# A change to a kernel

A Trainium2 kernel in raw Bass. Each change is traced through the code before it is run; then its result is given, and at the end why.

## The inputs

From the reference program:

~~~python
D_MODEL = 1024
BATCH = 1
SEQ = 1024
DEPTH = 2
HEAD_DIM = 64
ROPE_THETA = 10000.0
RMS_EPS = 1e-6
MIX_HALF = D_MODEL // 2
A_HEADS = MIX_HALF // HEAD_DIM
A_KV_HEADS = 2
IDX_HEADS = 8
IDX_DIM = 64
DSA_TOPK = 256
Q_BLOCK = 128
B_HEAD_DIM = 128
B_HEADS = MIX_HALF // B_HEAD_DIM
B_CHUNK = 64
C_WIDTH = MIX_HALF
C_BLOCKS = 8
C_BLOCK_W = C_WIDTH // C_BLOCKS
CONV_WIDTH = 4
RG_C = 8.0
D_HEADS = MIX_HALF // HEAD_DIM
D_KV_HEADS = 2
WINDOW = 128
MLP_HIDDEN = 4 * D_MODEL
N_EVEN = (DEPTH + 1) // 2
N_ODD = DEPTH // 2
EVEN_SPLITS = (A_HEADS * HEAD_DIM, A_KV_HEADS * HEAD_DIM, A_KV_HEADS * HEAD_DIM,
               IDX_HEADS * IDX_DIM, IDX_DIM, IDX_HEADS,
               MIX_HALF, MIX_HALF, MIX_HALF, MIX_HALF)
ODD_SPLITS = (C_WIDTH, C_WIDTH, D_HEADS * HEAD_DIM, D_KV_HEADS * HEAD_DIM, D_KV_HEADS * HEAD_DIM)
kernel_name = 'hybrid_dsa_hgrn2_rglru_swa_trunk'
~~~

The reference program's inputs, by name, type and shape:

~~~text
x: float32 [1, 1024, 1024]
positions: int32 [1, 1024]
norm_mix_g: float32 [2, 1024]
norm_mlp_g: float32 [2, 1024]
even_w_in: float32 [1, 1024, 3400]
even_w_out: float32 [1, 1024, 1024]
a_q_norm_g: float32 [1, 64]
a_k_norm_g: float32 [1, 64]
b_lb_logits: float32 [2, 512]
b_out_norm_g: float32 [1, 128]
odd_w_in: float32 [1, 1024, 1792]
odd_w_out: float32 [1, 1024, 1024]
c_conv_w: float32 [1, 4, 512]
c_conv_b: float32 [1, 512]
c_rgate_w: float32 [1, 8, 64, 64]
c_rgate_b: float32 [1, 512]
c_igate_w: float32 [1, 8, 64, 64]
c_igate_b: float32 [1, 512]
c_lambda: float32 [1, 512]
d_q_norm_g: float32 [1, 64]
d_k_norm_g: float32 [1, 64]
d_sinks: float32 [1, 8]
mlp_w_up: float32 [2, 1024, 4096]
mlp_w_down: float32 [2, 4096, 1024]
~~~

## The kernel

This version passes the check below. Parts that the changes do not touch are left out, as marked.

~~~python
from contextlib import ExitStack
import math
import numpy as np
import concourse.bass as bass
from concourse import mybir
ALU = mybir.AluOpType
ACT = mybir.ActivationFunctionType
AX_X = mybir.AxisListType.X
F32 = mybir.dt.float32
F32R = mybir.dt.float32r
BF16 = mybir.dt.bfloat16
# ... lines 12 to 17 stand in the diff
T = S // P
KC = D // P
HT = S // 2
HID = 4 * D
HD = 64
# ... lines 23 to 32 left out
R_GMIX, R_GMLP, R_CONVB, R_RB, R_IB, R_LAM, R_CONVW, R_LB, R_GB, R_AQ, R_AK, R_DQ, R_DK = (
    0, 16, 32, 36, 40, 44, 48, 64, 72, 73, 74, 75, 76)
N_ROWS = 77
class Count:
    def __init__(self, engine, semaphore):
        self.engine, self.semaphore, self.value = engine, semaphore, 0
    def mark(self, instruction):
        self.value += 1
        instruction.then_inc(self.semaphore, 1)
        return self.value
    def wait(self, value):
        if value > 0:
            self.engine.wait_ge(self.semaphore, value)
    def link(self, instruction):
        self.wait(self.mark(instruction))
def build(nc, a, inv_freq, out):
    with ExitStack() as ctx:
        base = (nc.sbuf_base + 31) // 32 * 32
        KB = 1024
        def at(name, off, shape, dt=F32):
            return nc.alloc_sbuf_tensor_at(name, shape, dt, offset=base + off)
        def sem(name):
            return ctx.enter_context(nc.semaphore(name))
        R_H, R_WH, R_WL, R_RAW, R_X, R_U, R_C = 0, 64 * KB, 96 * KB, 128 * KB, 136 * KB, 168 * KB, 200 * KB
# ... lines 57 to 62 left out
        x = at("x_res", R_X, [P, T, D])
        u_hi = at("u_hi", R_U, [P, MLP_GROUP, S], F32R)
        u_lo = at("u_lo", R_U + 16 * KB, [P, MLP_GROUP, S], F32R)
        co = [R_C]
# ... lines 67 to 72 left out
        lmask = at("lmask", co[0], [P, 7, P], I8)
        cbias = const("cbias", 256)
# ... lines 75 to 87 left out
        ang, kk, pf = (at(n, R_U + (4 + 4 * i) * KB, [P, S]) for i, n in enumerate(("ang", "kk", "pf")))
# ... lines 89 to 91 left out
        SCOFF = [0, 128]
        for q in range(2, T + 1):
            SCOFF.append(SCOFF[-1] + q * P)
        score = at("score", R_X, [P, SCOFF[T]])
        kT = at("kT", R_X + 18 * KB, [P, S])
        va = at("va", R_X + 22 * KB, [P, T, P])
        ikT = at("ikT", R_X + 26 * KB, [P, S])
        tmpB = at("tmpB", R_X + 26 * KB, [P, 2, HT])
        so = [R_X + 30 * KB]
        def small(name, cols, dt=F32):
            t = at(name, so[0], [P, cols], dt)
# ... lines 103 to 110 stand in the diff
        cosT = at("cosT", M1, [P, S])
        sinT = at("sinT", M1 + 4 * KB, [P, S])
        rl = at("rl", M1 + 8 * KB, [P, 2, HT])
        bT = at("bT", M1, [P, 4, S])
        qf = at("qf", M2, [P, 4, S])
        vtmp = at("vtmp", M2 + 12 * KB, [P, HT])
        xg = at("xg", M2, [P, 2, HT])
# ... lines 118 to 125 stand in the diff
        key_rms = [at("root0", M2 + 14 * KB, [P, HT]), at("root1", R_C, [P, HT])]
        iqL = at("iqL", R_U + 16 * KB, [P, 4, S], F32R)
        ikL = at("ikL", R_X + 26 * KB, [P, S], F32R)
        Lb = at("Lb", M2, [P, 4, 1024])
# ... lines 130 to 134 left out
        kv0 = at("kv0", R_X + 18 * KB, [P, 3 * S + HD], F32R)
# ... lines 136 to 138 left out
        vB = at("vB", R_X, [P, T, 512])
        sbg = at("sbg", R_X + 16 * KB, [P, 4, S])
        qh = at("qh", R_H + 16 * KB, [P, 4, S])
        bh = at("bh", R_H + 48 * KB, [P, 4, S])
        RING = 4
# ... lines 144 to 147 left out
        ek = at("ek", R_C, [P, 512])
        qe = at("qe", R_C + 2 * KB, [P, 512])
        oc = at("oc", R_U, [P, 4, S])
        dqT = at("dqT", R_U + 16 * KB, [P, 4, S])
        aa, th, ii, rc = (at(n, R_U + (16 + 4 * i) * KB, [P, S]) for i, n in enumerate(("aa", "th", "ii", "rc")))
# ... lines 153 to 163 left out
        kH1 = at("kH1", R_C, [P, S], F32R)
        kL1 = at("kL1", M2 + 12 * KB, [P, S], F32R)
        kv1 = at("kv1", R_U, [P, HD + 2 * S + HD], F32R)
        vL1, vH1 = (kv1[:, HD + i * S:HD + (i + 1) * S].rearrange("p (t c) -> p t c", t=T) for i in (0, 1))
        vL1w, vH1w = (kv1[:, i * S:(i + 1) * S + 2 * HD] for i in (0, 1))
        PTLd = at("PTLd", R_U + 9 * KB, [P, 2, 512], F32R)
# ... lines 170 to 175 stand in the diff
        w0 = a["even_w_in"][0].rearrange("(k p) c -> p k c", p=P)
        w1 = a["odd_w_in"][0].rearrange("(k p) c -> p k c", p=P)
        def cols(w, c):
            return [(slice(0, P), w[:, :, c:c + P])]
        def head_pair(w, c):
            return [(slice(0, HD), w[:, :, c:c + HD]), (slice(HD, P), w[:, :, c + 4 * HD:c + 5 * HD])]
        MIX0 = [("iq", j, cols(w0, I_Q + j * P)) for j in range(4)]
        MIX0 += [("ik", 0, cols(w0, I_K))]
        MIX0 += [("aq", j, head_pair(w0, A_Q + j * HD)) for j in range(4)]
# ... lines 185 to 221 left out
        raw_landed = [sem("raw_landed0"), sem("raw_landed1")]
        w_hi_ready, w_ready = sem("w_hi_ready"), sem("w_ready")
        x_landed = [sem(f"x_landed{t}") for t in range(T)]
        own_act, own_dve, own_pool = sem("own_act"), sem("own_dve"), sem("own_pool")
# ... lines 226 to 238 stand in the diff
        iq_moved = [sem("iq_moved0"), sem("iq_moved1")]
        sg_saved = [sem("sg_saved0"), sem("sg_saved1")]
        att = [{n: sem(f"{n}{l}") for n in (
            "k_hi", "v_hi", "k_lo", "v_lo", "q_hi", "q_lo", "qk_done", "masked", "negm_ready", "p_ready", "p_scaled",
# ... lines 243 to 291 left out
            return (proj_done, H_MLP1 + 8 * i + 2 * j + 2) if j < 4 else (down_done, G_MLP1 + 16 * i + 16)
        SC_ITEMS = [(q, bk, h) for q in range(2, T) for bk in range((q * P + P + 511) // 512) for h in range(NH)]
        SC_FIRST, SC_HALVES = 12, 8
        SC_PER = -(-len(SC_ITEMS) // SC_HALVES)
        def sc_items(p):
# ... lines 297 to 302 stand in the diff
                   for g in range(0, len(kb), 2)] for l in range(2)]
        def groups_of(layer, m):
            return [i for i, g in enumerate(GROUPS[layer]) if g[0] == m]
        def groups_to(layer, m):
            return sum(g[0] < m for g in GROUPS[layer])
        def output_halves(layer, u):
            q, kv = divmod(u, 2)
            k0 = 4 * layer + 2 * kv
            for par in range(2):
                part = slice(par * HD, par * HD + HD)
                src = ps[part, 6 + kv, par * 2 * P:(par + 1) * 2 * P].rearrange("p (k c) -> p k c", k=2)
                yield part, (slice(k0, k0 + 2), slice(q * P, (q + 1) * P)), src
        @block.sync
        def _(sp):
# ... lines 317 to 323 left out
            for t in range(T):
                sp.dma_start(x[:, t, :], a["x"][0, t * P:(t + 1) * P, :]).then_inc(x_landed[t], 16)
                if t == 0:
                    sp.dma_start(gain0[:], a["norm_mix_g"][0:1, :].to_broadcast((P, D))).then_inc(gain_landed, 16)
# ... lines 328 to 344 left out
            for n, (_, _, pieces) in enumerate(MIX0):
# ... lines 346 to 369 left out
            for n, (_, _, pieces) in enumerate(MIX1):
                load_unit(U_MIX1 + n, pieces)
                if n == 1:
                    sp.wait_ge(gw_zero, 1)
                    for i, w in enumerate(("c_rgate_w", "c_igate_w")):
# ... lines 375 to 385 left out
        def _(pool):
            own = Count(pool, own_pool)
# ... lines 388 to 404 left out
            def split_low(n):
                k = slot_of(n)
                pool.wait_ge(w_hi_ready, n + 1)
                g.tensor_tensor(w_lo[:, k, :], w_raw[:, n % 2, :], w_hi[:, k, :].bitcast(F32),
                                ALU.subtract).then_inc(w_ready, 1)
# ... lines 410 to 412 left out
            def split_mlp(first, group0):
                with pool.Fori(0, MLP_ITERS) as i:
                    for j in range(8):
# ... lines 416 to 423 left out
                        g.tensor_tensor(w_lo[:, j, :], w_raw[:, n % 2, :], w_hi[:, j, :].bitcast(F32),
                                        ALU.subtract).then_inc(w_ready, 1)
# ... lines 426 to 438 left out
            for l in range(7):
                B = 1 << l
# ... lines 441 to 448 left out
            for n in range(7 * T):
# ... lines 450 to 452 left out
                keys = kf[:, :, tk].rearrange("p h (b j) -> p h b j", j=2 * B)
# ... lines 454 to 480 left out
            pool.wait_ge(v_turned, N_VALUES)
# ... lines 482 to 494 left out
        def _(act):
            own = Count(act, own_act)
# ... lines 497 to 524 left out
            s.activation(cT[:], ps[:, 7, 0:N_ROWS], ACT.Copy).then_inc(ct_ready, 1)
# ... lines 526 to 530 left out
            def rope_part(layer, kind, j, hf, p):
# ... lines 532 to 537 left out
                if gain is None:
                    s.activation(xg[:, r % 2, :], src, ACT.Copy).then_inc(proj_free, 1)
# ... lines 540 to 545 left out
            def key_root(layer, hf):
# ... lines 547 to 549 left out
                s.activation(key_rms[layer][:], ps[:, 5, :], ACT.Sqrt, scale=1.0 / HD, bias=epsc[:]).then_inc(sdk_ready, 1)
            def query_root(layer):
                act.wait_ge(sq_used, 10 * layer + 8)
                s.activation(rq[:], ps[:, 5, 0:64], ACT.Sqrt, scale=1.0 / HD, bias=epsc[:]).then_inc(sdq_ready, 1)
            def values_part(i, dst, p, buf):
                act.wait_ge(proj_done, p + 1)
                s.activation(buf, ps[:, p % 4, :], ACT.Copy).then_inc(proj_free, 1)
                act.wait_ge(v_turned, i + 1)
                s.activation(dst, ps[:, 5, :].rearrange("p (t c) -> p t c", t=4), ACT.Copy).then_inc(v_ready, 1)
            def attention(layer, Q, QH, K, KH, V, VH, L, PTH):
                A, R = att[layer], PTH.shape[1]
                def query_high(q):
                    if q >= 2:
                        act.wait_ge(A["qk_done"], 8 * (q - 1))
                    s.activation(QH[:, q % 2], Q[:, :, q * P:(q + 1) * P], ACT.Copy).then_inc(A["q_hi"], 1)
                def probabilities(n):
# ... lines 566 to 570 left out
                    bias = negm[:, n % 4:n % 4 + 1]
                    if layer == 1:
                        s.activation(es[:, n % 4:n % 4 + 1], sinkb[:, h:h + 1], ACT.Exp, bias=bias)
                    s.activation(L[:, n % 4, 0:w], L[:, n % 4, 0:w], ACT.Exp, bias=bias,
                                 accum_out=rows[:, n % 4:n % 4 + 1]).then_inc(A["p_ready"], 1)
                def turned_high(g):
# ... lines 577 to 583 left out
                    s.activation(PTH[:, g % R, 0:w], ps[:, 4 + g % 2, 0:w], ACT.Copy).then_inc(A["pt_hi"], 1)
                if layer == 0:
                    act.wait_ge(b_moved[2], 16)
                s.activation(KH[:], K[:], ACT.Copy).then_inc(A["k_hi"], 1)
# ... lines 588 to 590 left out
                if layer == 0:
                    act.wait_ge(sg_saved[0], 64)
                    act.wait_ge(sg_saved[1], 64)
                    act.wait_ge(vb_saved, 16 * 8)
                    s.activation(kv0[:, 3 * S:], iw[:], ACT.Copy).then_inc(iw_rounded, 1)
                s.activation(VH, V[:], ACT.Copy).then_inc(A["v_hi"], 1)
                for m in range(N_PAIRS + 2):
                    if layer == 0 and m % 4 == 0 and m // 4 + 2 < T:
                        i, w = m // 4, (m // 4 + 3) * P
                        if i == 0:
                            act.wait_ge(thr_ready, 1)
                        blk = score[:, SCOFF[i + 2]:SCOFF[i + 2] + w]
                        s.activation(blk, blk, ACT.Copy, scale=sfl[:, i:i + 1]).then_inc(signs_back, 1)
                    before = groups_of(layer, m - 1)
                    if m < N_PAIRS:
                        probabilities(2 * m)
                    for g in before[:1]:
# ... lines 608 to 610 left out
                    for g in before[1:]:
# ... lines 612 to 614 left out
                    if m % 2 == 1 and m >= 3:
                        u = (m - 3) // 2
                        act.wait_ge(A["pv_done"], groups_to(layer, 2 * u + 2))
                        for part, dst, src in output_halves(layer, u):
                            ins = s.activation(h_hi[part, dst[0], dst[1]], src, ACT.Copy)
# ... lines 620 to 633 left out
            def index_query_high(q):
                if q >= 4:
                    act.wait_ge(sc_done, max(n for n, i in enumerate(SC_ITEMS) if i[0] == q - 2) + 1)
                for par in range(2):
                    part = slice(par * HD, par * HD + HD)
                    s.activation(iqS[q % 2][part, par:8:2, :], iqT[part, :, q * P:(q + 1) * P], ACT.Copy) \
                        .then_inc(iq_hi, 1)
            def index_query_move(q):
                act.wait_ge(iq_lo, q - 1)
                for par in range(2):
                    part, other = slice(par * HD, par * HD + HD), slice((1 - par) * HD, (1 - par) * HD + HD)
                    act.dma_start(iqS[q % 2][other, par:8:2, :].bitcast(F32),
# ... lines 646 to 657 stand in the diff
                        act.wait_ge(rope_done, rope_index(0, "ik", 0, 1) + 1)
                        act.dma_start(ikT[HD:P, :], ikT[0:HD, :]).then_inc(ik_copied, 16)
                        index_query_high(2)
                        index_query_high(3)
                        act.wait_ge(ik_copied, 16)
                        s.activation(ikH[:], ikT[:], ACT.Copy).then_inc(ik_hi, 1)
                        index_query_move(2)
                        index_query_move(3)
                    for n in sc_items(p):
                        q, bk, h = SC_ITEMS[n]
                        w = min(512, (q + 1) * P - bk * 512)
                        act.wait_ge(sc_done, n + 1)
                        if n >= 2:
                            act.wait_ge(sc_added, n - 1)
                        s.activation(rl[:, n % 2, 0:w], ps[:, 6 + n % 2, 0:w], ACT.Relu).then_inc(sc_read, 1)
# ... lines 673 to 676 left out
                    if kind == "av":
                        act.wait_ge(sc_done, len(SC_ITEMS))
# ... lines 679 to 688 left out
                    if kind == "ik":
                        act.wait_ge(iw_turned, hf + 1)
                        s.activation(iw[:, 32 * hf:32 * hf + 32].rearrange("p (t c) -> p t c", t=4),
                                     ps[:, 6, :].rearrange("p (t c) -> p t c", t=4)[:, :, HD:HD + 8], ACT.Copy,
                                     scale=float(np.float32(HD ** -0.5) * np.float32(8 ** -0.5))) \
# ... lines 694 to 696 left out
            act.wait_ge(sc_added, len(SC_ITEMS))
# ... lines 698 to 700 left out
            for kind, j, _ in MIX0[11:]:
                if kind == "bi" and j == 0:
                    for i in range(4):
                        s.activation(bT[:, i, :], bT[:, i, :], ACT.Ln).then_inc(lf_ready, 1)
                    act.wait_ge(lf_ready, 4)
                for hf in range(2):
                    tk = slice(hf * HT, (hf + 1) * HT)
                    src = ps[:, p % 4, :]
                    if kind == "bi":
                        if nb >= 1:
                            act.wait_ge(vb_saved, 16 * nb)
# ... lines 712 to 714 left out
                        act.wait_ge(v_ready, nv)
                        act.dma_start(scr_v[:, 4 * hf:4 * hf + 4, j * P:(j + 1) * P],
                                      tmpB[:, 1, :].rearrange("p (t c) -> p t c", t=4)).then_inc(vb_saved, 16)
# ... lines 718 to 721 left out
                    if kind == "bf":
                        s.activation(kf[:, j, tk], src, ACT.Sigmoid).then_inc(proj_free, 1)
                        act.wait_ge(proj_free, p + 1)
                        own.link(s.activation(bT[:, j, tk], kf[:, j, tk], ACT.Identity, scale=oml[:, j:j + 1],
                                              bias=lb[:, j:j + 1]))
                        own.link(s.activation(kf[:, j, tk], bT[:, j, tk], ACT.Identity, scale=-1.0, bias=onec[:]))
                    if kind == "bg":
                        if j == 0 and hf == 0:
                            act.wait_ge(vb_saved, 16 * nb)
# ... lines 731 to 746 left out
            act.dma_start(vB[:], scr_v).then_inc(hb_landed, 16)
            act.dma_start(sbg[:], scr_g).then_inc(hb_landed, 16)
            for n in range(HG_SLOTS):
                c, l = divmod(n, 7)
                if c < T:
# ... lines 752 to 767 left out
                    if l == L_KL_COPY:
# ... lines 769 to 771 left out
                        s.activation(klT[:], ps[:, 4, :], ACT.Copy).then_inc(hg["klT"], 1)
# ... lines 773 to 784 left out
                if d is not None:
                    act.wait_ge(hg["o_full"], d + 1)
                    s.activation(h_hi[:, 4:8, d * P:(d + 1) * P], heads(vB[:, d, :]), ACT.Copy).then_inc(hg["o_hi"], 1)
# ... lines 788 to 796 left out
            def gates(j):
# ... lines 798 to 800 left out
                s.activation(rr[:], ps[:, 4:6, :].rearrange("p b c -> p (b c)"), ACT.Sigmoid,
                             bias=cT[:, R_RB + j:R_RB + j + 1]).then_inc(gate_read, 1)
                s.activation(ii[:], ps[:, 6:8, :].rearrange("p b c -> p (b c)"), ACT.Sigmoid,
                             bias=cT[:, R_IB + j:R_IB + j + 1]).then_inc(gate_read, 1)
# ... lines 805 to 811 left out
            for kind, j, _ in MIX1:
                for hf in range(2):
# ... lines 814 to 822 left out
                    elif kind == "cx":
# ... lines 824 to 826 left out
                        s.activation(xpad[:, 3 + hf * HT:3 + (hf + 1) * HT], src, ACT.Copy).then_inc(proj_free, 1)
# ... lines 828 to 842 left out
            for j in range(4):
                s.activation(h_hi[:, j, :], oc[:, j, :], ACT.Copy).then_inc(oc_hi, 1)
# ... lines 845 to 850 left out
        def _(dve):
            own = Count(dve, own_dve)
# ... lines 853 to 865 left out
            def norm_low(phase, t):
                for b in range(2):
                    dve.wait_ge(n_hi, 16 * phase + 2 * t + b + 1)
                    if phase == 0:
                        dst = slice(t * P, (t + 1) * P)
                        v.tensor_tensor(h_lo[:, 4 * b:4 * b + 4, dst],
                                        ps[:, (2 * t + b) % 4, :].rearrange("p (k c) -> p k c", k=4),
                                        h_hi[:, 4 * b:4 * b + 4, dst].bitcast(F32), ALU.subtract).then_inc(n_lo, 1)
# ... lines 874 to 882 left out
            def add_bank(g, i, t, hf, first_x=None):
# ... lines 884 to 887 left out
                v.tensor_tensor(dst, ps[:, 4 + g % 4, :], dst, ALU.add).then_inc(x_added, 1)
# ... lines 889 to 896 left out
            dve.wait_ge(gain_landed, 16)
# ... lines 898 to 916 left out
            v.tensor_scalar(kk[:], kk[:], -1.0, math.pi / 2, ALU.mult, ALU.add).then_inc(tables_arg, 2)
# ... lines 918 to 920 left out
            link(v.tensor_tensor(sm[:, 0:4], l0, sm[:, 12:16], ALU.subtract))
            link(v.tensor_tensor(sm[:, 4:8], l1, sm[:, 12:16], ALU.subtract))
# ... lines 923 to 925 left out
            link(v.tensor_tensor(sm[:, 4:8], sm[:, 0:4], sm[:, 4:8], ALU.add))
            link(v.reciprocal(sm[:, 4:8], sm[:, 4:8]))
            link(v.tensor_tensor(lb[:], sm[:, 0:4], sm[:, 4:8], ALU.mult))
            link(v.tensor_scalar(oml[:], lb[:], -1.0, 1.0, ALU.mult, ALU.add))
            link(v.tensor_scalar(sm[:, 12:16], sm[:, 8:12], 2.0, None, ALU.add))
# ... lines 931 to 933 left out
            link(v.tensor_scalar(sm[:, 20:24], sm[:, 8:12], 2.0 / 17, 2.0 / 15, ALU.mult, ALU.add))
            for k in (13, 11, 9, 7, 5, 3, 1):
                link(v.tensor_tensor(sm[:, 20:24], sm[:, 20:24], sm[:, 8:12], ALU.mult))
                link(v.tensor_scalar(sm[:, 20:24], sm[:, 20:24], 2.0 / k, None, ALU.add))
            link(v.tensor_tensor(sm[:, 20:24], sm[:, 20:24], sm[:, 12:16], ALU.mult))
            link(v.tensor_tensor(sm[:, 20:24], sm[:, 20:24], sm[:, 16:20], ALU.add))
            link(v.tensor_scalar(sp_pos[:], sm[:, 20:24], 8.0, None, ALU.mult))
            link(v.tensor_scalar(sp_neg[:], sm[:, 20:24], -8.0, None, ALU.mult))
            def rotate(layer, kind, j, hf):
                r = rope_index(layer, kind, j, hf)
                tk = slice(hf * HT, (hf + 1) * HT)
# ... lines 945 to 951 left out
                if kind in ("ak", "dk"):
                    link(v.tensor_tensor(t2[:, b, :], xg[:, b, :], t2[:, b, :], ALU.add))
# ... lines 954 to 957 left out
                else:
                    dst = {"iq": iqT, "aq": qT, "dq": dqT}[kind][:, j, tk] if kind != "ik" else ikT[:, tk]
                    v.tensor_tensor(dst, xg[:, b, :], t2[:, b, :], ALU.add).then_inc(rope_done, 1)
            def query_scale(layer):
                dve.wait_ge(sdq_ready, layer + 1)
                link(v.reciprocal(rq[:], rq[:]))
                link(v.tensor_scalar(rq[:], rq[:], float(HD ** -0.5), None, ALU.mult))
            dve.wait_ge(tables_ready, 2)
            dve.wait_ge(proj_done, 1)
            def index_query_low(q):
                part = slice(q * P, (q + 1) * P)
                dve.wait_ge(iq_hi, 2 * (q - 1))
                for par in range(2):
                    half = slice(par * HD, par * HD + HD)
                    ins = v.tensor_tensor(iqL[half, :, part], iqT[half, :, part],
                                          iqS[q % 2][half, par:8:2, :].bitcast(F32), ALU.subtract)
                ins.then_inc(iq_lo, 1)
            def add_scores(n):
                q, bk, h = SC_ITEMS[n]
                w = min(512, (q + 1) * P - bk * 512)
                dst = score[:, SCOFF[q] + bk * 512:SCOFF[q] + bk * 512 + w]
                dve.wait_ge(sc_read, n + 1)
                if h == 0:
                    v.tensor_scalar(dst, rl[:, n % 2, 0:w], iw[:, 8 * q:8 * q + 1], None, ALU.mult) \
                        .then_inc(sc_added, 1)
                else:
                    dve.wait_ge(sc_added, n)
                    v.scalar_tensor_tensor(out=dst, in0=rl[:, n % 2, 0:w], scalar=iw[:, 8 * q + h:8 * q + h + 1],
                                           in1=dst, op0=ALU.mult, op1=ALU.add).then_inc(sc_added, 1)
                if h == NH - 1 and (q * P) // 512 == bk:
                    dve.wait_ge(sc_added, n + 1)
                    diag = score[:, SCOFF[q] + q * P:SCOFF[q] + (q + 1) * P]
                    link(v.tensor_tensor(diag, diag, cbias[:, P:2 * P], ALU.add))
                if bk == 0 and h == 2 and 4 <= q + 1 < T:
# ... lines 992 to 1000 stand in the diff
                    dve.wait_ge(ik_hi, 1)
                    v.tensor_tensor(ikL[:], ikT[:], ikH[:].bitcast(F32), ALU.subtract).then_inc(ik_lo, 1)
                for n in sc_items(p + 1):
                    add_scores(n)
                rotate(0, kind, j, hf)
            query_scale(0)
            def block_of(q):
                return score[:, SCOFF[q]:SCOFF[q] + (q + 1) * P]
            NB = T - 2
            marks = [0, 0]
            def count(n, q, level, op, dst):
                w = (q + 1) * P
                own.wait(marks[n % 2])
                marks[n % 2] = own.mark(v.tensor_scalar(cdump[:, n % 2, 0:w], block_of(q), level, 0.0, op, ALU.add,
                                                        accum_out=dst))
                return marks[n % 2]
            nn = 0
            for q in range(2, T):
                m = count(nn, q, 0.0, ALU.is_ge, cnt[:, q - 2:q - 1])
                nn += 1
            own.wait(m)
            link(v.tensor_scalar(sfl[:, 0:NB], cnt[:, 0:NB], float(TOPK), None, ALU.is_ge))
            for q in range(2, T):
                n_keys = (q + 1) * P
                link(v.tensor_scalar(kth[:, q - 2:q - 1], sfl[:, q - 2:q - 1], float(2 * TOPK - n_keys - 1),
                                     float(n_keys - TOPK + 1), ALU.mult, ALU.add))
            link(v.tensor_scalar(sfl[:, 0:NB], sfl[:, 0:NB], 2.0, -1.0, ALU.mult, ALU.add))
# ... lines 1028 to 1035 stand in the diff
            dve.wait_ge(sc_read, len(SC_ITEMS))
            def candidate(group, taken, bit):
                own.wait(taken)
                g0, g1 = group
                link(v.tensor_scalar(tkc[:, g0:g1].bitcast(I32), tkb[:, g0:g1].bitcast(I32), 1 << bit, None,
                                     ALU.bitwise_or))
            def take(group):
# ... lines 1043 to 1064 stand in the diff
            def choose_keys(q, part):
                i = q - 2
                blk, w = block_of(q), (q + 1) * P
                eq = cdump[:, 0, 0:w]
                if part == 0:
                    dve.wait_ge(signs_back, i + 1)
                    own.wait(count(1, q, thr[:, i:i + 1], ALU.is_gt, cnt[:, i:i + 1]))
                    link(v.tensor_scalar(need[:, i:i + 1], cnt[:, i:i + 1], -1.0, float(TOPK), ALU.mult, ALU.add))
                    link(v.tensor_scalar(eq, blk, thr[:, i:i + 1], None, ALU.is_equal))
                if part == 1:
                    link(v.tensor_tensor_scan(pref[:, 0:w], onec[:].to_broadcast((P, w)), eq, 0.0, ALU.mult, ALU.add))
                if part == 2:
                    link(v.scalar_tensor_tensor(out=eq, in0=pref[:, 0:w], scalar=need[:, i:i + 1], in1=eq,
                                                op0=ALU.is_le, op1=ALU.mult))
                if part == 3:
                    link(v.scalar_tensor_tensor(out=blk, in0=blk, scalar=thr[:, i:i + 1], in1=eq,
                                                op0=ALU.is_gt, op1=ALU.add))
                    link(v.tensor_scalar(blk, blk, BIG, -BIG, ALU.mult, ALU.add))
                    diag = score[:, SCOFF[q] + q * P:SCOFF[q] + (q + 1) * P]
                    link(v.tensor_tensor(diag, diag, cbias[:, P:2 * P], ALU.add))
            def log_decay(i):
                h, c = i // T, i % T
                part = bh[:, h, c * P:(c + 1) * P]
                if c == 0:
                    dve.wait_ge(b_moved[h], 16)
                v.tensor_tensor_scan(part, onec[:].to_broadcast((P, P)), part, 0.0, ALU.mult, ALU.add) \
                    .then_inc(b_ready, 1)
            def attention(layer, Q, QH, QL, K, KH, KL, V, VH, VL, L, PTH, PTL, bias_of):
                A, R = att[layer], PTH.shape[1]
                nbank = [0]
                def query_low(q):
                    part = slice(q * P, (q + 1) * P)
                    dve.wait_ge(A["q_hi"], q + 1)
                    v.tensor_tensor(QL[:, :, part], Q[:, :, part], QH[:, q % 2].bitcast(F32), ALU.subtract) \
                        .then_inc(A["q_lo"], 1)
                def masked_logits(n):
# ... lines 1101 to 1112 left out
                    for bk in range((w + 511) // 512):
                        wb = min(512, w - bk * 512)
                        v.tensor_tensor_reduce(L[:, n % 4, bk * 512:bk * 512 + wb], ps[:, 2 * (n % 2) + bk, 0:wb],
                                               bias_of(q)[:, bk * 512:bk * 512 + wb], rq[:, c:c + 1], -3e38,
                                               ALU.add, ALU.max, mx[:, m0 + bk:m0 + bk + 1]) \
# ... lines 1118 to 1126 left out
                def scale(n):
                    q, h = A_ITEMS[n]
                    w = len(key_blocks(layer, q)) * P
                    c = slice(n % 4, n % 4 + 1)
# ... lines 1131 to 1133 left out
                    if layer == 1:
                        link(v.tensor_tensor(rows[:, c], rows[:, c], es[:, c], ALU.add))
# ... lines 1136 to 1138 left out
                def turned_low(g):
# ... lines 1140 to 1146 left out
                    v.tensor_tensor(PTL[:, g % R, 0:w], ps[:, 4 + g % 2, 0:w], PTH[:, g % R, 0:w].bitcast(F32),
                                    ALU.subtract).then_inc(A["pt_lo"], 1)
                dve.wait_ge(A["k_hi"], 1)
                v.tensor_tensor(KL, K[:], KH[:].bitcast(F32), ALU.subtract).then_inc(A["k_lo"], 1)
                query_low(0)
                dve.wait_ge(A["v_hi"], 1)
                v.tensor_tensor(VL, V[:], VH.bitcast(F32), ALU.subtract).then_inc(A["v_lo"], 1)
                for m in range(N_PAIRS + 2):
                    before = groups_of(layer, m - 1)
# ... lines 1156 to 1179 left out
            dve.wait_ge(b_ready, 4 * T)
            dve.wait_ge(att[0]["o_lo"], 2 * T)
            for n in range(HG_SLOTS):
                c, l = divmod(n, 7)
                if c < T:
# ... lines 1185 to 1190 left out
                    v.tensor_tensor(cl[:, n % RING, :].rearrange("p (h b j) -> p h b j", h=4, j=2 * B), bb, ref,
                                    ALU.subtract).then_inc(hg["diff"], 1)
                    if l == L_KL_ARG:
# ... lines 1194 to 1196 left out
                        v.tensor_tensor(heads(ek[:]), bh[:, :, tk], last, ALU.subtract).then_inc(hg["kl_arg"], 1)
                d = after_chunk(n, R_STATE)
                if d is not None:
# ... lines 1200 to 1214 left out
                    v.tensor_reduce(ss[:, 0:4], heads(ps[:, 7, :]), AX_X, ALU.add).then_inc(hg["o_ss"], 1)
# ... lines 1216 to 1235 left out
                if 0 <= c < T:
                    if l == 0:
# ... lines 1238 to 1243 left out
                        if c == 0:
                            dve.wait_ge(masks_ready, 7)
                            dve.wait_ge(hb_landed, 32)
# ... lines 1247 to 1315 left out
            for c in (0, HD + 2 * S):
                v.tensor_copy(kv1[:, c:c + HD], onec[:].to_broadcast((P, HD))).then_inc(blanks_ready, 1)
# ... lines 1318 to 1323 left out
        def _(pe):
# ... lines 1325 to 1420 left out
            def turn_values(i, p, buf, n_rope):
# ... lines 1422 to 1424 left out
                if i:
                    pe.wait_ge(v_ready, i)
                for t in range(4):
                    ins = t_.transpose(ps[:, 5, t * P:(t + 1) * P], buf[:, t * P:(t + 1) * P], ident[:])
                ins.then_inc(v_turned, 1)
            def attention(layer, QH, QL, KH, KL, VH, VL, L, PTH, PTL):
                A, R = att[layer], PTH.shape[1]
# ... lines 1432 to 1434 left out
                def logits(n):
# ... lines 1436 to 1438 left out
                    part = slice(h // 4 * HD, h // 4 * HD + HD)
# ... lines 1440 to 1460 left out
                def outputs(g):
# ... lines 1462 to 1465 left out
                    if g == 0:
                        pe.wait_ge(A["v_lo"], 1)
                        if layer == 1:
                            pe.wait_ge(blanks_ready, 2)
                        else:
                            pe.wait_ge(iw_rounded, 1)
# ... lines 1472 to 1514 left out
            for n, (kind, j, _) in enumerate(MIX0):
                for hf in range(2):
                    items = list(sc_items(p))
                    def scores(k):
                        for m in items[k * SC_PER // KC:(k + 1) * SC_PER // KC]:
# ... lines 1520 to 1526 left out
                            if m >= 2:
                                pe.wait_ge(sc_read, m - 1)
                            t_.matmul(ps[:, 6 + m % 2, 0:w], iqS[q % 2][:, h, :], ikH[:, ks], start=True, stop=False)
                            t_.matmul(ps[:, 6 + m % 2, 0:w], iqS[q % 2][:, h, :], ikL[:, ks], start=False, stop=True) \
                                .then_inc(sc_done, 1)
# ... lines 1532 to 1538 left out
            pe.wait_ge(v_ready, nv)
            pe.wait_ge(sc_read, len(SC_ITEMS))
# ... lines 1541 to 1545 left out
            for n in range(HG_SLOTS):
                c, l = divmod(n, 7)
                if c < T:
                    tk = slice(c * P, (c + 1) * P)
                    for i in ([8 * c] if l == 0 else []) + [8 * c + l + 1]:
# ... lines 1551 to 1554 left out
                        for h in range(4):
                            hs = slice(h * P, (h + 1) * P)
                            keys, queries = (cl[:, n % RING, hs],) * 2 if i % 8 else (kf[:, h, tk], qh[:, h, tk])
# ... lines 1558 to 1568 left out
                if d is not None:
# ... lines 1570 to 1574 left out
                    else:
                        pe.wait_ge(hb_landed, 32)
# ... lines 1577 to 1631 left out
            pe.wait_ge(v_ready, nv)
# ... lines 1633 to 1663 left out
~~~

## The check

Each version is built for the chip and then run in the instruction-level simulator with its race detector on. The run must end, and the outputs must be finite and agree with the reference within bounds. A version can fail by a data race, a semaphore race, a deadlock, NaN or inf, wrong values, a read of memory that it has not written, or a refusal by the build. The simulator fills memory that was never written with NaN and refuses most reads of bytes that still belong to an earlier tile.

## Change 1, to the kernel above

~~~diff
--- before.py
+++ after.py
@@ -12,6 +12,8 @@
 F16 = mybir.dt.float16
 I32 = mybir.dt.int32
 I8 = mybir.dt.int8
+I16 = mybir.dt.int16
+U16 = mybir.dt.uint16
 P = 128
 S = 1024
 D = 1024
@@ -103,8 +105,11 @@
             so[0] += cols * 4
             return t
         iw = small("iw", 64)
+        tkb_at = so[0] + 32
         tkc, tkb, cnt, kth, sfl, thr, need, keep = (
             small(n, 8, I32 if n == "keep" else F32) for n in ("tkc", "tkb", "cnt", "kth", "sfl", "thr", "need", "keep"))
+        tkb_lo16 = at("tkb_lo16", tkb_at, [P, 8, 2], U16)
+        tkb_hi16 = at("tkb_hi16", tkb_at, [P, 8, 2], I16)
         qT = at("qT", R_U, [P, 4, S])
         iqT = at("iqT", R_U + 16 * KB, [P, 4, S])
         kf = at("kf", R_U + 16 * KB, [P, 4, S])
@@ -118,8 +123,10 @@
         sq = at("sq", M2 + 4 * KB, [P, 2, HT])
         t2 = at("t2", M2 + 8 * KB, [P, 2, HT])
         cdump = at("cdump", R_C, [P, 2, 1024], BF16)
-        masks = {7: at("mask7", R_C, [P, 1024], BF16), 6: at("mask6", R_C + 2 * KB, [P, 896], BF16),
-                 5: at("mask5", R_X + 30 * KB + 512, [P, 768], BF16)}
+        score_lo16 = at("score_lo16", R_X, [P, SCOFF[T], 2], U16)
+        score_hi16 = at("score_hi16", R_X, [P, SCOFF[T], 2], I16)
+        low_keys = {7: at("low_keys7", R_C, [P, 1024], U16), 6: at("low_keys6", R_C + 2 * KB, [P, 896], U16),
+                    5: at("low_keys5", R_X + 30 * KB + 512, [P, 768], U16)}
         pref = at("pref", R_C + 2 * KB, [P, 1024], F16)
         iqS = [at("iqS0", M1 + 12 * KB, [P, 8, P], F32R), at("iqS1", R_X + 22 * KB, [P, 8, P], F32R)]
         ikH = at("ikH", R_C, [P, S], F32R)
@@ -170,6 +177,7 @@
         gw = at("gw", R_C, [P, 8, P])
         ub = at("ub", R_C, [P, 2, HT])
         ps = ctx.enter_context(nc.psum_tensor("ps", [P, 8, 512], F32))
+        signs = at("signs", R_X, [P, 1536], I8)
         scr_v = nc.dram_tensor("scr_v", (P, T, 512), F32, kind="Internal").ap()
         scr_g = nc.dram_tensor("scr_g", (P, 4, S), F32, kind="Internal").ap()
         scr_cs = nc.dram_tensor("scr_cs", (P, 2, S), F32, kind="Internal").ap()
@@ -226,13 +234,13 @@
         (const_landed, cs_saved, cs_landed, consts_built, tables_arg, tables_ready, ct_turned, ct_ready, small_arg,
          small_exp, n_sd, n_xn, n_turned, n_hi, n_lo, proj_done, proj_free, down_done, x_added, u_hi_ready, u_squared, u_ready,
          rot_done, rot_read, rope_done, sq_used, sdq_ready, sdk_ready, rq_ready, iw_turned, iw_ready, ik_copied,
-         v_turned, v_ready, sc_done, sc_read, sc_added, thr_ready, mask_ready, mask_counted, signs_back, gain_landed, iw_rounded, blanks_ready, vb_saved, lf_ready, b_ready, hb_landed,
+         v_turned, v_ready, sc_done, sc_read, sc_added, thr_ready, level_ready, level_counted, signs_back, gain_landed, iw_rounded, blanks_ready, vb_saved, lf_ready, b_ready, hb_landed,
          masks_ready, gw_zero, gw_landed, conv_done, gate_done, gate_read, a_ready, frac_ready, root_ready, oc_ready,
          oc_hi, oc_lo, out_saved) = (sem(n) for n in (
              "const_landed cs_saved cs_landed consts_built tables_arg tables_ready ct_turned ct_ready small_arg "
              "small_exp n_sd n_xn n_turned n_hi n_lo proj_done proj_free down_done x_added u_hi_ready u_squared u_ready "
              "rot_done rot_read rope_done sq_used sdq_ready sdk_ready rq_ready iw_turned iw_ready ik_copied "
-             "v_turned v_ready sc_done sc_read sc_added thr_ready mask_ready mask_counted signs_back gain_landed iw_rounded blanks_ready vb_saved lf_ready b_ready hb_landed "
+             "v_turned v_ready sc_done sc_read sc_added thr_ready level_ready level_counted signs_back gain_landed iw_rounded blanks_ready vb_saved lf_ready b_ready hb_landed "
              "masks_ready gw_zero gw_landed conv_done gate_done gate_read a_ready frac_ready root_ready oc_ready "
              "oc_hi oc_lo out_saved").split())
         ik_hi, ik_lo, iq_hi, iq_lo = (sem(n) for n in ("ik_hi", "ik_lo", "iq_hi", "iq_lo"))
@@ -297,6 +305,9 @@
             i = (p - SC_FIRST) * SC_PER
             return range(i, min(i + SC_PER, len(SC_ITEMS))) if 0 <= p - SC_FIRST < SC_HALVES else range(0)
         BIT_FIRST, BITS = SC_FIRST + SC_HALVES + 1, 31
+        HIGH_BITS, LOW_BITS = 15, 16
+        LEVELS = HIGH_BITS + 1 + LOW_BITS
+        LONG = range(5, T)
         def key_blocks(layer, q):
             return list(range(q + 1)) if layer == 0 else list(range(max(q - 1, 0), q + 1))
         GROUPS = [[(m, kb[g:g + 2], g) for m in range(N_PAIRS) for kb in [key_blocks(l, m // 4)]
@@ -646,12 +657,17 @@
                                   iqL[part, :, q * P:(q + 1) * P].bitcast(F32)) \
                         .then_inc(iq_moved[q % 2], 16)
             def count_masks(p):
-                if 0 <= p - BIT_FIRST < BITS:
-                    for i, q in enumerate(range(5, T)):
-                        n = 3 * (p - BIT_FIRST) + i
-                        act.wait_ge(mask_ready, n + 1)
-                        s.activation(masks[q][:], masks[q][:], ACT.Copy, accum_out=cnt[:, q - 2:q - 1]) \
-                            .then_inc(mask_counted, 1)
+                level = p - BIT_FIRST
+                if 0 <= level < LEVELS:
+                    act.wait_ge(level_ready, level + 1)
+                    for i, q in enumerate(reversed(LONG)):
+                        w = (q + 1) * P
+                        if level <= HIGH_BITS:
+                            keys = score_hi16[:, SCOFF[q]:SCOFF[q] + w, 1]
+                        else:
+                            keys = low_keys[q][:]
+                        s.activation(signs[:, 0:w], keys, ACT.Sign,
+                                     bias=tkc[:, q - 2:q - 1], accum_out=cnt[:, q - 2:q - 1]).then_inc(level_counted, 1)
             for kind, j, _ in MIX0[:11]:
                 for hf in range(2):
                     if p == SC_FIRST:
@@ -992,9 +1008,6 @@
                     index_query_low(q + 1)
             for p, (kind, j, hf) in enumerate(ROPE0):
                 if p + 1 == SC_FIRST:
-                    link(v.tensor_copy(score[:, 0:P], cbias[:, P:2 * P]))
-                    link(v.memset(score[:, P:2 * P], 0.0))
-                    link(v.tensor_copy(score[:, 2 * P:3 * P], cbias[:, P:2 * P]))
                     dve.wait_ge(iw_ready, 2)
                     index_query_low(2)
                     index_query_low(3)
@@ -1028,8 +1041,8 @@
             for q in range(2, T):
                 link(v.tensor_scalar(block_of(q), block_of(q), sfl[:, q - 2:q - 1], None, ALU.mult))
             link(v.memset(tkb[:], 0.0))
-            short, long_ = (0, 3), (3, NB)
-            taken_short = taken_long = own.value
+            short, lg = (0, 3), slice(3, NB)
+            taken_short = own.value
             dumps = {2: ps[:, 6, 0:384], 3: ps[:, 7, 0:512], 4: ps[:, 6:8, :].rearrange("p b c -> p (b c)")[:, 0:640]}
             before = {2: 4, 3: 4, 4: 3}
             dumped = {2: 0, 3: 0, 4: 0}
@@ -1043,22 +1056,54 @@
                 g0, g1 = group
                 link(v.tensor_tensor(keep[:, g0:g1], cnt[:, g0:g1], kth[:, g0:g1], ALU.is_ge))
                 return own.mark(v.copy_predicated(tkb[:, g0:g1], keep[:, g0:g1], tkc[:, g0:g1]))
-            own.wait(own.value)
-            for b in range(BITS):
-                candidate(long_, taken_long, BITS - 1 - b)
-                for i, q in enumerate(range(5, T)):
-                    v.tensor_scalar(masks[q][:], block_of(q), tkc[:, q - 2:q - 1], None, ALU.is_ge) \
-                        .then_inc(mask_ready, 1)
-                candidate(short, taken_short, BITS - 1 - b)
-                for q in range(2, 5):
-                    own.wait(dumped[before[q]])
-                    dumped[q] = own.mark(v.tensor_scalar(dumps[q], block_of(q), tkc[:, q - 2:q - 1], 0.0, ALU.is_ge,
-                                                         ALU.add, accum_out=cnt[:, q - 2:q - 1]))
-                own.wait(dumped[4])
-                taken_short = take(short)
-                dve.wait_ge(mask_counted, 3 * b + 3)
-                taken_long = take(long_)
-            own.wait(taken_long)
+            for q in LONG:
+                link(v.tensor_scalar(kth[:, q - 2:q - 1], kth[:, q - 2:q - 1], 2.0, -float((q + 1) * P),
+                                     ALU.mult, ALU.add))
+            v.memset(tkc[:, lg], 0.5 - 2.0 ** (HIGH_BITS - 1)).then_inc(level_ready, 1)
+            dve.wait_ge(level_ready, 1)
+            keepf = keep[:, lg].bitcast(F32)
+            for n in range(LEVELS):
+                if n < HIGH_BITS:
+                    bit, back = 2.0 ** (HIGH_BITS - 1 - n), 2.0 ** (HIGH_BITS - 2 - n)
+                    if n == HIGH_BITS - 1:
+                        back = 0.0
+                elif n > HIGH_BITS:
+                    bit, back = 2.0 ** (LEVELS - 1 - n), 2.0 ** (LEVELS - 2 - n)
+                    if n == LEVELS - 1:
+                        back = 1.0
+                if n != HIGH_BITS:
+                    link(v.tensor_scalar(tkb[:, lg], tkc[:, lg], back, None, ALU.add))
+                if n < BITS:
+                    candidate(short, taken_short, BITS - 1 - n)
+                    for q in range(2, 5):
+                        own.wait(dumped[before[q]])
+                        dumped[q] = own.mark(v.tensor_scalar(dumps[q], block_of(q), tkc[:, q - 2:q - 1], 0.0, ALU.is_ge,
+                                                             ALU.add, accum_out=cnt[:, q - 2:q - 1]))
+                    own.wait(dumped[4])
+                    taken_short = take(short)
+                dve.wait_ge(level_counted, 3 * n + 3)
+                if n != HIGH_BITS:
+                    link(v.tensor_tensor(keepf, cnt[:, lg], kth[:, lg], ALU.is_ge))
+                    v.scalar_tensor_tensor(out=tkc[:, lg], in0=keepf, scalar=-bit, in1=tkb[:, lg],
+                                           op0=ALU.mult, op1=ALU.add).then_inc(level_ready, 1)
+                    dve.wait_ge(level_ready, n + 2)
+                else:
+                    link(v.tensor_scalar(need[:, lg], tkc[:, lg], -1.0, -0.5, ALU.mult, ALU.add))
+                    for q in LONG:
+                        i = q - 2
+                        link(v.scalar_tensor_tensor(out=kth[:, i:i + 1], in0=kth[:, i:i + 1], scalar=-float((q + 1) * P),
+                                                    in1=cnt[:, i:i + 1], op0=ALU.add, op1=ALU.subtract))
+                        part = slice(SCOFF[q], SCOFF[q] + (q + 1) * P)
+                        link(v.scalar_tensor_tensor(out=low_keys[q][:], in0=score_hi16[:, part, 1], scalar=need[:, i:i + 1],
+                                                    in1=score_lo16[:, part, 0], op0=ALU.is_equal, op1=ALU.mult))
+                    v.memset(tkc[:, lg], 0.5 - 2.0 ** (LOW_BITS - 1)).then_inc(level_ready, 1)
+                    dve.wait_ge(level_ready, n + 2)
+            link(v.tensor_copy(score[:, 0:P], cbias[:, P:2 * P]))
+            link(v.memset(score[:, P:2 * P], 0.0))
+            link(v.tensor_copy(score[:, 2 * P:3 * P], cbias[:, P:2 * P]))
+            link(v.tensor_copy(tkb_hi16[:, lg, 1], need[:, lg]))
+            link(v.tensor_scalar(tkb_lo16[:, lg, 0], tkc[:, lg], -1.0, 0.5, ALU.mult, ALU.add))
+            own.wait(taken_short)
             link(v.tensor_tensor(thr[:, 0:NB], tkb[:, 0:NB], sfl[:, 0:NB], ALU.mult))
             v.memset(need[:], 0.0).then_inc(thr_ready, 1)
             dve.wait_ge(thr_ready, 1)
~~~

### Trace

1. The hunks in order.
- Imports: `I16`, `U16`.
- Smalls: `tkb_lo16` and `tkb_hi16` view the 32 bytes of `tkb`.
- R_X and R_C: `score_lo16`/`score_hi16` view `score`. `low_keys` 7/6/5 replace `masks` at the same offsets.
- `signs`: I8, 1536 bytes at R_X.
- Semaphores: `mask_ready`/`mask_counted` become `level_ready`/`level_counted`.
- Constants: HIGH_BITS 15, LOW_BITS 16, LEVELS 32, LONG = 5..7.
- ACT `count_masks`: three Sign activations per level, all written to `signs`, sums to `cnt`.
- DVE prologue: three writes of score columns 0..383 are removed, to return after the search.
- DVE search: new long path on `tkc`, `tkb`, `keep`, `kth`, `need`, `low_keys`.

2. Addresses. `SCOFF` runs 0, 128, 384, 768, 1280, 1920, 2688, 3584, 4608. `signs` covers bytes 0..1535, which is score columns 0..383, exactly blocks 0 and 1. The largest w is 1024 bytes. No counted block (q from 2) is touched. `low_keys5` begins at 30 KB + 512, after iw (256 bytes) and eight smalls of 32 bytes, and its 1536 bytes end at 32 KB. `tkb_at = so[0] + 32` skips `tkc` and lands on `tkb`. All of these fit.

3. Does anything need score columns 0..383 early? `block_of(q)` is read from q=2 on, and the bias for q=0 and 1 is used in attention. The three writes now follow `dve.wait_ge(level_counted, 3 * n + 3)` at n=31, i.e. 96, so they come after all ACT writes to `signs`, and before `thr_ready`. This closes.

4. High search arithmetic. `tkc` starts at 0.5 - 16384, so Sign(key + tkc) is +1 exactly for key >= 16384, and the sum is 2c - w. `kth` becomes 2k - w. At n=0 bit is 16384 and back is 8192: a kept bit moves tkc by -8192, a dropped one by +8192. At n=14 bit is 1 and back 0, so tkc ends at -0.5 - H either way. Level 15 counts keys above H. `need` = -tkc - 0.5 = H. Negative floats have negative I16 high halves and never pass a positive candidate.

5. Switch and low search. `kth` + (-w) - cnt gives 2(k - c_hi) - w. `low_keys` holds the low half where the high half equals H, else 0, and candidates are at least 1. At n=16 bit is 32768 and back 16384. At n=31 bit is 1 and back 1, so tkc = 0.5 - L. Then `tkb_lo16` gets L at index 0 and `tkb_hi16` gets H at index 1, the right little-endian halves. The values are exact in fp32.

6. Could the handshake stall? `level_ready` gets 1 from the memset and one more per level for 32 levels, 33 in all. ACT waits 1..32; DVE waits n+2, last 33. `level_counted` rises by 3 per level, DVE waits 3, 6, ..., 96. ACT needs level 31 at p = 21 + 31 = 52. The splits suggest 27 units of two halves, p up to 53, but the call sites of `count_masks` are left out. No printed line stalls.

7. Operand legality. ACT reads I16 at step 2 from a 2-byte-aligned address in SBUF and writes I8 to SBUF; the accumulator is fp32 in `cnt`. DVE's `scalar_tensor_tensor` mixes I16, U16 and an fp32 pointer scalar. The Trainium skill describes conversion to fp32 on load and element alignment only, and both hold. `keep[:, lg].bitcast(F32)` is 4-byte to 4-byte.

8. DVE ordering. The removed `own.wait(own.value)` stood before the masks that overlay `cdump`. The new `low_keys` writes come at n=15, after many `link` calls whose waits cover every earlier own mark. `tkc[:, lg]` is rewritten only after ACT's three counts of that level. `candidate(short)` writes columns 0..2 only. `need` is read under links before its memset. `taken_short` is waited for at the end. Closed.

9. ACT ordering on `signs`. In one level the loop is `for i, q in enumerate(reversed(LONG))`: q=7 writes bytes 0..1023, q=6 writes 0..895, q=5 writes 0..767. The only wait, `act.wait_ge(level_ready, level + 1)`, stands before the loop. Is anything between the three writes? Each has `.then_inc(level_counted, 1)`, but ACT never waits on `level_counted`. The old code wrote three separate buffers, `masks[q]`, so no pair overlapped there.

10. Across levels the pair is closed: level 1's q=7 waits level_ready 2, which DVE raises after level_counted 3. Level 15 to 16 is the same, 48 before 17. So the open pairs are q=7/q=6, q=7/q=5 and q=6/q=5 in every one of 32 levels.

11. Does queue order close them? The Trainium skill states that ScalarE's queue is strict FIFO, and also that back-to-back ACTIVATEs overlap by about 93 ns; FIFO issue is not a stated completion order. The kernel's own handling of unread dumps is telling. `count` waits `own.wait(marks[n % 2])` before rewriting a `cdump` half that nobody reads. The short search waits `own.wait(dumped[before[q]])` before rewriting PSUM banks 6 and 7, also unread. Both are same-engine write-after-write pairs given a semaphore on a hot path. `signs` is the same kind of dump without it. Descending width keeps each write inside the last one but orders nothing.

12. Weighing. Arithmetic, addresses, counts and cross-engine order hold. The remaining fault is the repeated, unordered overwrite of `signs` by ACT, met at level 0 between q=7 and q=6 on every schedule. The values would still be right, since `signs` is never read. The forecast is that the race detector reports a data race there. The doubt is whether it accepts two writes in order from one engine; if so, the version should pass.

Verdict before the run: it fails with a data race (chance of passing: 39 in 100).

### Result

The version read memory that it had not written, or went out of bounds.

~~~text
RuntimeError: Attempt to read data for sbuf tensor score_hi16_119 (id: 76) accessed memory that's potentially conflicting with
  - score_89 (line 55, 
~~~

## Trying a fix

The message says that a read named by `score_hi16_119` met bytes held by `score_89`; the rest of the list is cut. Change 1 allocates `score_hi16` at R_X with `at`, as a second tensor over `score`. Every block from q=2 was last written as `score`, and no line writes through `score_hi16`. The first such read is likely level 0 of `count_masks`. `score_lo16` meets the same refusal at level 15. The slip also runs backwards: `tkb_hi16` and `tkb_lo16` write bytes that the `thr` product reads as `tkb`. The repair gives half-word access under the owning tensor: all four names become bitcast views. Step 9's unordered `signs` writes lie behind this stop, so ACT also waits for its previous count.

~~~diff
--- before.py
+++ after.py
@@ -106,9 +106,8 @@
             return t
         iw = small("iw", 64)
-        tkb_at = so[0] + 32
         tkc, tkb, cnt, kth, sfl, thr, need, keep = (
             small(n, 8, I32 if n == "keep" else F32) for n in ("tkc", "tkb", "cnt", "kth", "sfl", "thr", "need", "keep"))
-        tkb_lo16 = at("tkb_lo16", tkb_at, [P, 8, 2], U16)
-        tkb_hi16 = at("tkb_hi16", tkb_at, [P, 8, 2], I16)
+        tkb_lo16 = tkb[:].bitcast(U16).rearrange("p (c h) -> p c h", h=2)
+        tkb_hi16 = tkb[:].bitcast(I16).rearrange("p (c h) -> p c h", h=2)
         qT = at("qT", R_U, [P, 4, S])
         iqT = at("iqT", R_U + 16 * KB, [P, 4, S])
@@ -124,6 +123,6 @@
         t2 = at("t2", M2 + 8 * KB, [P, 2, HT])
         cdump = at("cdump", R_C, [P, 2, 1024], BF16)
-        score_lo16 = at("score_lo16", R_X, [P, SCOFF[T], 2], U16)
-        score_hi16 = at("score_hi16", R_X, [P, SCOFF[T], 2], I16)
+        score_lo16 = score[:].bitcast(U16).rearrange("p (c h) -> p c h", h=2)
+        score_hi16 = score[:].bitcast(I16).rearrange("p (c h) -> p c h", h=2)
         low_keys = {7: at("low_keys7", R_C, [P, 1024], U16), 6: at("low_keys6", R_C + 2 * KB, [P, 896], U16),
                     5: at("low_keys5", R_X + 30 * KB + 512, [P, 768], U16)}
@@ -662,4 +661,6 @@
                     act.wait_ge(level_ready, level + 1)
                     for i, q in enumerate(reversed(LONG)):
+                        if i:
+                            act.wait_ge(level_counted, 3 * level + i)
                         w = (q + 1) * P
                         if level <= HIGH_BITS:
~~~

Reads and writes of the halves now carry the names `score` and `tkb`, so the owner of the bytes matches. The added waits, 3 * level + 1 and + 2, are reached by ACT's own earlier counts and cannot stall. The main risk is the bitcast: printed ones keep four bytes, while these need the last dimension to double. The mixed-type switch at level 15 has not been shown to run either. The evidence favours a pass moderately. Chance of passing: 66 in 100.

The patched version passed the check.

The pass confirms that resizing bitcasts of `score` and `tkb` are accepted, and that the whole patched version runs; it was not run on a chip. For the half-word reads and writes the bytes and order are unchanged, so those hunks only settle ownership: they quiet the check and leave what the kernel does there as it was. The two waits per level do add order between ACT's counts. Whether they were needed, and whether the `tkb` hunk was, no run tested alone.

## Why change 1 failed

The rule is the printed check's: most reads are refused when their bytes still belong to another tensor, and each `at(...)` call allocates one. Before the change, the long blocks' `masks` were written and counted under their own names and `score` was read as `score`, so no alias read arose. For this read only the checker objects: address, element size and step match the passing form, and `level_ready` orders it after DVE's linked writes.

The trace in hindsight. Step 1 called `tkb_lo16` and `tkb_hi16` views of `tkb`, and said that `score_lo16` and `score_hi16` view `score`. All four are separate `at(...)` allocations, and the second claim hid the refused read. Step 2 closed the overlays with "All of these fit", which tests extents only. Step 7 tested dtype and alignment, and step 5 tested little-endian halves. None asked who writes `score_hi16` under that name before ACT reads it. The check's wording about bytes that "still belong to an earlier tile" was enough to forecast a refused read. The neighbouring code used `.bitcast(F32)` and `.bitcast(I32)` for dtype changes.

Steps 9 to 12 staked the forecast on the three overlapping `signs` writes. If the refused read is level 0's q=7, the run stopped before the second of them, so it neither confirms nor refutes that race. The patched version orders each pair with `act.wait_ge(level_counted, 3 * level + i)`, so its pass leaves the question open too. The counts of 33 for `level_ready` and 96 for `level_counted` recount correctly.

To carry over. When a change reads existing data in another dtype, check whether the new name is a bitcast of the written tensor or a second allocation at its offset. In this checker most reads of the second are refused unless those bytes were written under that name, even if address and ordering are right.
